# A change to a kernel

A Trainium2 kernel in raw Bass. Each change is traced through the code before it is run; then its result is given, and at the end why.

## The inputs

From the reference program:

~~~python
D_MODEL = 1024
BATCH = 1
SEQ = 512
DEPTH = 2
N_A_LAYERS = DEPTH // 2
N_B_LAYERS = DEPTH - N_A_LAYERS
EPS = 1e-6
A_HEADS = 8
A_DK = 128
A_DV = 256
A_QK_W = A_HEADS * A_DK
A_V_W = A_HEADS * A_DV
A_CONV_CH = 2 * A_QK_W + A_V_W
A_IN_W = A_CONV_CH + A_V_W + 2 * A_HEADS
CONV_W = 4
CHUNK = 64
B_Q_HEADS = 32
B_KV_HEADS = 4
B_GROUP = B_Q_HEADS // B_KV_HEADS
B_HD = 64
B_W = B_Q_HEADS * B_HD
B_KV_W = B_KV_HEADS * B_HD
WINDOW = 128
BLOCK = 128
N_BUCKETS = 32
MAX_DIST = 128
N_MIXERS = 2
POOL_WINDOWS = (2, 4, 8, 16)
N_POOL_GROUPS = len(POOL_WINDOWS)
POOL_GROUP_DIM = D_MODEL // N_POOL_GROUPS
CONV_KERNEL = 31
D_FF = ((8 * D_MODEL // 3 + 255) // 256) * 256
RMS_EPS = 1e-6
LN_EPS = 1e-5
FFN_RESIDUAL_WEIGHT = 0.5
N_POOL_LAYERS = len(range(0, DEPTH, N_MIXERS))
N_CONV_LAYERS = len(range(1, DEPTH, N_MIXERS))
_drawn_inputs = setup_inputs
def setup_inputs(seed=0):
    out = dict(first_inputs(seed))
    for name, value in second_inputs(seed + 1).items():
        if name != "x":
            out[name + "_2"] = value
    return out
def setup_inputs(seed=0):
    import zlib
    import numpy as np
    out = dict(_drawn_inputs(seed))
    spreads = {}
    factors = {'a_norm': 2.756,
     'a_o_gain': 4.891,
     'kv_norm': 8.0,
     'k_gain': 8.0,
     'b_norm': 8.0,
     'b_q_gain': 8.0,
     'b_sinks': 64.0,
     'pool_b_2': 200.0,
     'conv_b_pw1_2': 200.0,
     'conv_b_dw_2': 200.0,
     'conv_ln_b_2': 200.0,
     'conv_b_pw2_2': 200.0,
     'norm_g_2': 8.0,
     'ffn_w_in_2': 4.272,
     'ffn_w_out_2': 4.262,
     'pool_w_2': 2.956,
     'pool_scale_2': 32.184,
     'conv_w_pw1_2': 35.339,
     'conv_w_dw_2': 35.662,
     'conv_ln_g_2': 64.0,
     'conv_w_pw2_2': 26.998}
    for name, (base, spread) in spreads.items():
        noise = np.random.default_rng([zlib.crc32(name.encode()), seed]).standard_normal(out[name].shape)
        drawn = base * np.exp(spread * noise) if base else spread * noise
        out[name] = __import__('jax').numpy.asarray(drawn.astype(out[name].dtype))
    for name, factor in factors.items():
        out[name] = (out[name] * factor).astype(out[name].dtype)
    return out
~~~

## The kernel

This version passes the check below. Parts that the changes do not touch are left out, as marked.

~~~python
import math
from contextlib import ExitStack
import numpy as np
import concourse.bass as bass
from concourse import mybir
F32 = mybir.dt.float32
F32R = mybir.dt.float32r
ACT = mybir.ActivationFunctionType
ALU = mybir.AluOpType
P = 128
D = 1024
T = 512
KC = D // P
TC = T // P
A_HEADS, A_DK, A_DV, TAPS = 8, 128, 256, 4
# ... lines 16 to 19 left out
B_HEADS, B_KV, B_HD = 32, 4, 64
B_W, B_KV_W = B_HEADS * B_HD, B_KV * B_HD
WINDOW = 128
# ... lines 23 to 28 stand in the diff
PE_STEPS = 5
PE_TAPS = SHIFTS * PE_STEPS
POOL_PAD = 8
LEVELS = 5
BK = 32
TILE = 2048
# ... lines 35 to 37 left out
A_TILES = "IIII" + A_BODY * (A_PAIRS - 2) + "IIIIII" + "IIFFOO"
B_STEPS = B_HEADS // 4
B_TILES = "II" + "IIO" * (B_STEPS - 1) + "O"
FF_TILES = "II" + "IIO" * (FF_STEPS - 1) + "O"
TILES = A_TILES + "II" + B_TILES
T_KV = len(A_TILES)
T_B = T_KV + 2
T_FF = [len(TILES)]
TILES += FF_TILES
T_POOL = len(TILES)
# ... lines 48 to 54 left out
T_PW2 = len(TILES)
TILES += "O" * 4
# ... lines 57 to 62 stand in the diff
def in_before(t):
    return 2 * TILES[:t].count("I") + 8 * TILES[:t].count("F")
def out_before(t):
    return 8 * (TILES[:t].count("O") + TILES[:t].count("P"))
def pairs_before(t):
    return TILES[:t].count("O") + TILES[:t].count("F")
def at(f, t, i, period):
    return f(t) if i is None else i * (f(t + period) - f(t)) + f(t)
class Marks:
    def __init__(self, sem, names):
        self.sem, self.names = sem, names
        self.n, self.pos, self.next = len(names), {x: k for k, x in enumerate(names)}, 0
        assert len(self.pos) == self.n
    def begin(self, eng, done=0):
        if done < self.n:
            eng.sem_inc(self.sem, self.n - done)
        self.next = -done
    def done(self, name, ins):
        assert self.names[self.next % self.n] == name, (name, self.names[self.next % self.n])
        self.next += 1
        ins.then_inc(self.sem, 1)
    def wait(self, eng, name, i=0):
        eng.wait_ge(self.sem, i * self.n + (self.n + self.pos[name] + 1))
    def before(self, eng, name, i=0):
        eng.wait_ge(self.sem, i * self.n + (self.pos[name] + 1))
# ... lines 88 to 110 left out
def build(nc, x, a_norm, a_w_in, a_conv, a_A_log, a_dt_bias, a_o_gain, a_w_out, kv_norm, w_kv,
# ... lines 112 to 115 left out
    with ctx:
        def sb(name, shape, dt=F32, into=ctx):
            return into.enter_context(nc.sbuf_tensor(name, shape, dt))
# ... lines 119 to 124 stand in the diff
        w_hi = sb("w_hi", [P, 2, TILE], F32R)
        w_lo = sb("w_lo", [P, 2, TILE], F32R)
        a_hi = sb("a_hi", [P, 2, 2, T], F32R)
        a_lo = sb("a_lo", [P, 2, 2, T], F32R)
# ... lines 129 to 147 left out
        NORM_COLS = 7 * T
        B_COLS = 15688
        with ExitStack() as s:
            n_sq = sb("n_sq", [P, 2, T], into=s)
            n_sum = sb("n_sum", [P, T], into=s)
            n_rb = sb("n_rb", [P, T], into=s)
            n_rstd = sb("n_rstd", [P, T], into=s)
            n_h = sb("n_h", [P, 2, T], into=s)
# ... lines 156 to 204 left out
        with ExitStack() as s:
            sb("below_q", [P, NORM_COLS + 4 * T + 2 * T + T + TC * B_HD + P + 2 * 4 * 2 * P + 9 * 8], into=s)
# ... lines 207 to 215 stand in the diff
            sb("above_b", [P, B_COLS - 4 * T - 4 * TC * 256 - KC - P], into=s)
            band = sb("band", [P, 4, TC, P + 2 * POOL_PAD], into=s)
# ... lines 218 to 225 left out
        with ExitStack() as s:
            sb("below_out", [P, NORM_COLS], into=s)
# ... lines 228 to 233 stand in the diff
        ps = ctx.enter_context(nc.psum_tensor("ps", [P, 8, T], F32))
        raw_loaded = [sem("raw_loaded0"), sem("raw_loaded1")]
        hi_done = sem("hi_done")
        lo_done = sem("lo_done")
        chunk_done = sem("chunk_done")
        in_free = sem("in_free")
        out_free = sem("out_free")
        pair_ready = sem("pair_ready")
        a_hi_ready = sem("a_hi_ready")
# ... lines 243 to 261 left out
        SQUARES_LEFT = {POOL_STAT: (6, 7), 4: (6, 7), LAST_STAT: (7,)}
# ... lines 263 to 268 left out
        def col(name, k):
            c = PARAMS[name] + k
            return cols[:, c:c + 1]
        def cols256(w, c):
            return w[:, c].rearrange("(k p) n -> p k n", p=P)
        def rows256(w, r):
            return w[r, :].rearrange("(k p) n -> p k n", p=P)
        def load(sp, t, src, i=None, period=0):
            sp.wait_ge(lo_done, at(lambda u: u - 2 + SPLIT_CREDIT + 1, t, i, period))
            n = 1024 if len(src.shape) == 3 and src.shape[1] == 2 else 256
            dst = w_raw[:, t % 2].rearrange("p (k n) -> p k n", n=n)
            sp.dma_start(dst, src).then_inc(raw_loaded[t % 2], 16)
        def round_tile(act, t, i=None, period=0):
# ... lines 282 to 291 stand in the diff
                pe.wait_ge(h_ready, h_from + k + 1)
                for c in range(2):
                    w, dst = slice(k * 256 + c * P, k * 256 + c * P + P), ps[:, banks[c]]
# ... lines 295 to 297 left out
                    if k == KC - 1:
                        ins.then_inc(chunk_done, 1)
# ... lines 300 to 303 left out
        def products(dst, terms):
            for k, (wh, wl, xh, xl) in enumerate(terms):
                last = k == len(terms) - 1
                nc.tensor.matmul(dst, wh, xh, start=(k == 0), stop=False)
                nc.tensor.matmul(dst, wh, xl, start=False, stop=False)
# ... lines 309 to 315 stand in the diff
                bank = 2 * ((in_before(t) // 2) % 2)
                pe.wait_ge(in_free, at(in_before, t, i, period) + (IN_CREDIT if all_free else IN_CREDIT - 2))
                if h_from is not None:
                    arriving(pe, h_from, wh, wl, (bank, bank + 1), read, behind)
                    return
                for c in range(2):
                    terms = []
                    for k in range(KC):
                        w = slice(k * 256 + c * P, k * 256 + c * P + P)
                        terms.append((wh[:, w], wl[:, w], h_hi[:, k], h_lo[:, k]))
                    products(ps[:, bank + c], terms).then_inc(chunk_done, 1)
                    if c == 0 and between is not None:
# ... lines 328 to 341 stand in the diff
                src = ps[:, 4 + n % 4]
                if bias is not None:
                    ins = nc.vector.scalar_tensor_tensor(xT[:, n], src, col(bias, n), xT[:, n], ALU.add, ALU.add)
                else:
                    ins = nc.vector.scalar_tensor_tensor(xT[:, n], src, scale, xT[:, n], ALU.mult, ALU.add)
                ins.then_inc(out_free, 1)
                if stat is not None and n >= 2:
                    dve_sum(dve, stat, n - 1)
        def wait_chunk(eng, t, c, i=None, period=0):
            eng.wait_ge(chunk_done, at(chunks_before, t, i, period) + (c + 1 + CHUNK_CREDIT))
        def out_added(eng, t, n):
            eng.wait_ge(out_free, out_before(t) + n + 1 + OUT_CREDIT)
        def in_all_free(eng, t, i=None, period=0):
            eng.wait_ge(in_free, at(in_before, t, i, period) + IN_CREDIT)
        def out_all_free(eng, t, i=None, period=0):
            eng.wait_ge(out_free, at(out_before, t, i, period) + OUT_CREDIT)
        def act_squares(act, m, ready, src=None):
# ... lines 359 to 439 left out
        def dve_h(dve, m, q, gain, prev_tile=None):
# ... lines 441 to 456 left out
        def act_h(act, q, after={}):
# ... lines 458 to 462 left out
        def act_gained(act, m, q, t, gain, last=None):
# ... lines 464 to 497 left out
        ROWS = [slice(BK * n, BK * n + BK) for n in range(4)]
# ... lines 499 to 611 left out
            gates_dve.done("sp", v.tensor_tensor(g["t1"][:], g["t1"][:], g["t3"][:], ALU.add))
# ... lines 613 to 627 left out
        def gate_col(name, i, a):
            return gate[name][:, :, bass.ds(i * 2 + a, 1)]
        def pe_filler(pe, tiles, i=None, period=0, h_from=None):
# ... lines 631 to 637 stand in the diff
                        for _ in range(2 * KC):
                            yield
                        continue
                    if TILES[u] == "F":
                        pe.wait_ge(pair_ready, pairs_before(u) + 1)
                        buf = pairs_before(u) % 2
                        for n in range(8):
                            pe.wait_ge(in_free, in_before(u) + (n - 1 + IN_CREDIT))
# ... lines 646 to 965 left out
        def dve_pair(dve, t, src, i=None, period=0):
# ... lines 967 to 1069 left out
            a_dve.done("u1", v.tensor_tensor(pairs_of(binv_T, BK), mask8(LEVELS), pairs_of(binv_T, BK), ALU.subtract))
# ... lines 1071 to 1494 left out
        def dve_b(dve, j, pp):
# ... lines 1496 to 1559 left out
            else:
                add_chunks(dve, t_out, range(0, 2), i, NB)
# ... lines 1562 to 1602 stand in the diff
            round_tile(act, t + 2)
# ... lines 1604 to 1640 stand in the diff
            split_tile(dve, t + 2)
# ... lines 1642 to 1662 stand in the diff
                split_tile(dve, end + 1)
                dve_gained(dve, q, gain, lambda n: add_chunks(dve, end, (n,), scale=0.5))
            return ending
        def dve_ff_stat(dve, m):
            def ending(end):
                add_chunks(dve, end, range(0, 8), scale=0.5, stat=m)
            return ending
        pool_step, pool_biased, pool_zeroed = sem("pool_step"), sem("pool_biased"), sem("pool_zeroed")
        POOL_BANK = (0, 2, 6, 0)
        pool_consts = sem("pool_consts")
        pool_g_made, pool_g_out = sem("pool_g_made"), sem("pool_g_out")
        def gp_pool_consts(pool):
# ... lines 1675 to 1682 left out
            for g in range(4):
# ... lines 1684 to 1695 left out
                pool.wait_ge(pool_consts, n)
                step(pool.affine_select(out=band[:, g], in_=band[:, g], compare_op=ALU.is_ge, fill=0.0,
                                        base=half - POOL_PAD - 1, pattern=[[0, TC], [1, width_]],
                                        channel_multiplier=-1))
                pool.wait_ge(pool_consts, n)
                own = band[:, g, :, POOL_PAD:POOL_PAD + P]
                step(nc.gpsimd.tensor_tensor(own, own, ident[:].rearrange("p (o q) -> p o q", o=1)
                                             .to_broadcast([P, TC, P]), ALU.subtract))
            return n
# ... lines 1705 to 1711 stand in the diff
                    pe.wait_ge(pool_g_out, 1)
                for c in range(TC):
                    t = slice(c * P, c * P + P)
                    terms = []
# ... lines 1716 to 1720 left out
            def pooled(g):
                pe.wait_ge(pool_g_out, (1, 3, 3, 4)[g])
                for n in (2 * g, 2 * g + 1):
                    pe.wait_ge(out_free, out_before(T_POOL) + (n - 4 + OUT_CREDIT + 1))
# ... lines 1725 to 1731 left out
                    ins.then_inc(chunk_done, 1)
            pe.wait_ge(lo_done, T_POOL + 1 + SPLIT_CREDIT)
            in_all_free(pe, T_POOL)
            by_matrix(0)
            by_matrix(1)
# ... lines 1737 to 1743 stand in the diff
            pooled(1)
# ... lines 1745 to 1769 left out
            def add(n):
                wait_chunk(dve, T_POOL, n)
                dve.wait_ge(pool_biased, n + 1)
                v.scalar_tensor_tensor(xT[:, n], ps[:, 4 + n % 4], col("pool_scale", n), xT[:, n], ALU.mult,
                                       ALU.add).then_inc(out_free, 1)
                if n == 1:
                    split_tile(dve, T_POOL + 1)
# ... lines 1777 to 1789 left out
        glu_scratch = nc.dram_tensor("glu_scratch", [KC, P, GLU_W], F32, kind="Internal").ap()
# ... lines 1791 to 1839 left out
        ln_summed = sem("ln_summed")
# ... lines 1841 to 1847 stand in the diff
                nc.tensor.matmul(dst, wh[:, w], a_lo[:, buf, k], start=False, stop=False)
                ins = nc.tensor.matmul(dst, wl[:, w], a_hi[:, buf, k], start=False, stop=k == 1)
                if k == 1:
                    ins.then_inc(chunk_done, 1)
            pe.wait_ge(out_free, out_before(t) + OUT_CREDIT)
# ... lines 1853 to 1856 left out
            pe.wait_ge(pair_ready, pairs_before(t) + 1)
# ... lines 1858 to 1884 left out
        def act_glu(act, base, i=None):
# ... lines 1886 to 1933 left out
        def dve_glu(dve, base, i=None):
# ... lines 1935 to 2250 left out
        def gain_of(name, first=0):
            return lambda n: (name, first + n)
        block = ctx.enter_context(nc.Block())
        @block.sync
        def _(sp):
# ... lines 2256 to 2287 left out
            def ff(f):
                t, (l, k) = T_FF[f], FF_W[f]
# ... lines 2290 to 2301 stand in the diff
            ff(1)
# ... lines 2303 to 2313 left out
        def _(pool):
# ... lines 2315 to 2325 left out
                               ).then_inc(bias_loaded[pp], 16)
# ... lines 2327 to 2337 stand in the diff
            gp_sums(pool, 4)
# ... lines 2339 to 2347 left out
        def _(act):
# ... lines 2349 to 2369 left out
                    act_b(act, j, pp)
# ... lines 2371 to 2376 stand in the diff
            act_gained(act, 4, 5, T_POOL, gain_of("norm_g", 2 * KC), last=T_FF[1] + 1)
# ... lines 2378 to 2388 left out
        def _(dve):
# ... lines 2390 to 2405 left out
            with dve.Fori(0, B_KV - 1) as j:
                for pp in range(2):
# ... lines 2408 to 2421 stand in the diff
# ... lines 2422 to 2433 left out
            with pe.Fori(0, B_KV - 1) as j:
                for pp in range(2):
# ... lines 2436 to 2441 stand in the diff
# ... lines 2442 to 2451 left out
def kernel(**inputs):
# ... lines 2453 to 2458 left out
    for name in _INS:
        a = _np.ascontiguousarray(inputs[name])
        arrays[f"in_{name}_dram"] = a
        args.append(nc.dram_tensor(f"in_{name}_dram", a.shape, _mybir.dt.from_np(a.dtype), kind="ExternalInput").ap())
# ... lines 2463 to 2466 left out
~~~

## The check

Each version is built for the chip and then run in the instruction-level simulator with its race detector on. The run must end, and the outputs must be finite and agree with the reference within bounds. A version can fail by a data race, a semaphore race, a deadlock, NaN or inf, wrong values, a read of memory that it has not written, or a refusal by the build. The simulator fills memory that was never written with NaN and refuses most reads of bytes that still belong to an earlier tile. The race detector takes semaphore waits and drains, with what follows from them, as order. Queue order serves between TensorE's matmuls and transposes, except in the row-tile case below; on another engine it does not order a compute instruction's write after an earlier compute instruction's read, whatever the distance. It also counts as data races, when nothing orders them, two engines on one PSUM bank and 32-partition quadrant, reads included; two matmuls from different row tiles of one tiling mode into one bank and quadrant; and two Pool instructions in which different Q7 cores both read or both write the same 16 partitions, the cores being counted from each operand's start partition. A wait on an engine's compute instruction covers its earlier compute instructions. Most reads of SBUF or PSUM bytes last written under another tensor's name are refused, padding included.

## Change 1, to the kernel above

~~~diff
--- before.py
+++ after.py
@@ -23,6 +23,8 @@
 BUCKETS, MAX_DIST = 32, 128
 FF = 2816
 FF_STEPS = FF // 256
+HT = T // 2
+PLAIN = 2
 DW = 31
 DW_PAD = DW // 2
 SHIFTS = 4
@@ -57,6 +59,11 @@
 T_FF.append(len(TILES))
 TILES += FF_TILES
 CHUNKS = {"I": 2, "O": 8, "F": 8, "P": 8}
+def weight_slot(t):
+    f = sum(t > first + 4 for first in T_FF)
+    if f and t < T_FF[f - 1] + 2 + 3 * (FF_STEPS - 1):
+        return (T_FF[f - 1] + f - 1) % 2
+    return (t + f) % 2
 CHUNK_CREDIT, SPLIT_CREDIT, IN_CREDIT, OUT_CREDIT = 1, 2, 4, 8
 def chunks_before(t):
     return sum(CHUNKS[k] for k in TILES[:t])
@@ -119,6 +126,8 @@
         def sem(name):
             return ctx.enter_context(nc.semaphore(name))
         xT = sb("xT", [P, KC, T])
+        with ExitStack() as s:
+            mix_late = sb("mix_late", [P, 4, 4, 2, HT], F32R, into=s)
         h_hi = sb("h_hi", [P, KC, T], F32R)
         h_lo = sb("h_lo", [P, KC, T], F32R)
         w_raw = sb("w_raw", [P, 2, TILE])
@@ -207,9 +216,22 @@
             q_hi = sb("q_hi", [P, 2, 2, T], F32R, into=s)
             q_lo = sb("q_lo", [P, 2, T], F32R, into=s)
         with ExitStack() as s:
-            sb("below_c", [P, NORM_COLS], into=s)
-            f_gate = sb("f_gate", [P, 2, T], into=s)
+            sb("below_f", [P, NORM_COLS], into=s)
             f_hid = sb("f_hid", [P, 2, T], into=s)
+            mix_early = sb("mix_early", [P, 3, 4, 2, HT], F32R, into=s)
+            with ExitStack() as s2:
+                sb("below_m", [P, 4 * 2 * T], into=s2)
+                hs_b = sb("hs_b", [P, 4, T], into=s2)
+                mix_t3 = sb("mix_t3", [P, 4, HT], into=s2)
+                hs_a = sb("hs_a", [P, 4, T], into=s2)
+                mix_t2 = sb("mix_t2", [P, 4, HT], into=s2)
+            wg = sb("wg", [P, 7, 2, T], F32R, into=s)
+            wu = sb("wu", [P, 3, 2, T], F32R, into=s)
+        f_gate = n_h
+        mix_t4 = n_sq[:].rearrange("p a (b n) -> p (a b) n", n=HT)
+        mix_s1, mix_s2 = (x[:].rearrange("p (k n) -> p k n", n=P) for x in (n_sum, n_rb))
+        with ExitStack() as s:
+            sb("below_c", [P, NORM_COLS + 4 * T], into=s)
             pool_g = sb("pool_g", [P, 4, TC, 256], into=s)
             pool_bs = sb("pool_bs", [P, KC], into=s)
             pool_zero = sb("pool_zero", [P, P], F32R, into=s)
@@ -228,6 +250,7 @@
             y_tok = sb("y_tok", [P, TC, D], into=s)
         rel_scratch = nc.dram_tensor("rel_scratch", [B_HEADS, 3 * P], F32, kind="Internal").ap()
         rel_band = bass.AP(tensor=rel_scratch.tensor, offset=0, ap=[[3 * P, B_HEADS], [1, P], [1, 2 * P]])
+        band_scratch = nc.dram_tensor("band_scratch", [P, 4 * TC * (P + 2 * POOL_PAD)], F32, kind="Internal").ap()
         gate_scratch = nc.dram_tensor("gate_scratch", [2, A_HEADS, T], F32, kind="Internal").ap()
         gate_rows = [bass.AP(tensor=gate_scratch.tensor, offset=u * A_HEADS * T, ap=[[T, A_HEADS], [0, P], [1, T]])
                      for u in range(2)]
@@ -282,10 +305,10 @@
             act.wait_ge(raw_loaded[t % 2], at(lambda u: 16 * (u // 2 + 1), t, i, period))
             if t >= 2 or i is not None:
                 act.wait_ge(chunk_done, at(lambda u: chunks_before(u - 1) + CHUNK_CREDIT, t, i, period))
-            nc.scalar.activation(w_hi[:, t % 2], w_raw[:, t % 2], ACT.Copy).then_inc(hi_done, 1)
+            nc.scalar.activation(w_hi[:, weight_slot(t)], w_raw[:, t % 2], ACT.Copy).then_inc(hi_done, 1)
         def split_tile(dve, t, i=None, period=0):
             dve.wait_ge(hi_done, at(lambda u: u + 1, t, i, period))
-            nc.vector.tensor_tensor(w_lo[:, t % 2], w_raw[:, t % 2], w_hi[:, t % 2].bitcast(F32),
+            nc.vector.tensor_tensor(w_lo[:, weight_slot(t)], w_raw[:, t % 2], w_hi[:, weight_slot(t)].bitcast(F32),
                                     ALU.subtract).then_inc(lo_done, 1)
         def arriving(pe, h_from, wh, wl, banks, read=None, behind={}):
             for k in range(KC):
@@ -309,7 +332,7 @@
                 m = nc.tensor.matmul(dst, wl, xh, start=False, stop=last)
             return m
         def pe_tile(pe, t, i=None, period=0, h_from=None, all_free=False, between=None, read=None, behind={}):
-            kind, slot = TILES[t], t % 2
+            kind, slot = TILES[t], weight_slot(t)
             pe.wait_ge(lo_done, at(lambda u: u + 1 + SPLIT_CREDIT, t, i, period))
             wh, wl = w_hi[:, slot], w_lo[:, slot]
             if kind == "I":
@@ -328,14 +351,16 @@
                         between()
             else:
                 pe.wait_ge(pair_ready, at(lambda u: pairs_before(u) + 1, t, i, period))
-                buf = pairs_before(t) % 2
-                for n in range(8):
-                    pe.wait_ge(out_free, at(out_before, t, i, period) + (n - 4 + OUT_CREDIT + 1))
-                    terms = []
-                    for k in range(2):
-                        w = slice(k * D + n * P, k * D + n * P + P)
-                        terms.append((wh[:, w], wl[:, w], a_hi[:, buf, k], a_lo[:, buf, k]))
-                    products(ps[:, 4 + n % 4], terms).then_inc(chunk_done, 1)
+                pe_out(pe, t, range(8), i, period)
+        def pe_out(pe, t, ns, i=None, period=0):
+            wh, wl, buf = w_hi[:, weight_slot(t)], w_lo[:, weight_slot(t)], pairs_before(t) % 2
+            for n in ns:
+                pe.wait_ge(out_free, at(out_before, t, i, period) + (n - 4 + OUT_CREDIT + 1))
+                terms = []
+                for k in range(2):
+                    w = slice(k * D + n * P, k * D + n * P + P)
+                    terms.append((wh[:, w], wl[:, w], a_hi[:, buf, k], a_lo[:, buf, k]))
+                products(ps[:, 4 + n % 4], terms).then_inc(chunk_done, 1)
         def add_chunks(dve, t, ns, i=None, period=0, scale=1.0, bias=None, stat=None):
             for n in ns:
                 dve.wait_ge(chunk_done, at(chunks_before, t, i, period) + (n + 1 + CHUNK_CREDIT))
@@ -631,7 +656,7 @@
             def parts():
                 for u in tiles:
                     pe.wait_ge(lo_done, at(lambda w: w + 1 + SPLIT_CREDIT, u, i, period))
-                    wh, wl = w_hi[:, u % 2], w_lo[:, u % 2]
+                    wh, wl = w_hi[:, weight_slot(u)], w_lo[:, weight_slot(u)]
                     if h_from is not None and u == tiles[0]:
                         pe.wait_ge(in_free, in_before(u) + IN_CREDIT - 2)
                         arriving(pe, h_from, wh, wl, (0, 1))
@@ -1562,41 +1587,352 @@
                 split_tile(dve, t + 3, j, NB)
                 add_chunks(dve, t_out, range(2, 8), i, NB)
         f_silu, f_gated = sem("f_silu"), sem("f_gated")
+        band_stored, band_loaded = sem("band_stored"), sem("band_loaded")
+        MIX = (1, 2, 5, 6, 7, 3, 4)
+        MIX_SUMS = (5, 6, 7, 3)
+        STEPS = FF_STEPS - PLAIN
+        mix_sums, mix_hi, mix_lo = sem("mix_sums"), sem("mix_hi"), sem("mix_lo")
+        hs_made, hs_summed, hs_hi, hs_lo = sem("hs_made"), sem("hs_summed"), sem("hs_hi"), sem("hs_lo")
+        mix_pe = Marks(sem("mix_pe"), ["g1", "g2", "g5", "g6", "u1", "u2", "g7", "u6", "u5", "g3", "g4", "u7", "u3", "u4"])
+        mix_act = Marks(sem("mix_act"), ["p1g", "p5g", "u2g", "p1u", "u2u", "p5u", "s22", "s0", "s21"])
+        mix_dve = Marks(sem("mix_dve"), ["c11g", "c11u", "c22g", "c12g", "c22u", "h22", "c12u", "h0"])
+        MIX_BANK = {"g": {1: 0, 6: 0, 7: 0, 4: 0, 2: 1, 5: 3, 3: 3}, "u": {1: 2, 6: 2, 7: 2, 4: 2, 2: 1, 5: 1, 3: 1}}
+        def half_bank(b):
+            return ps[:, b, 0:HT]
+        def step_at(f, s):
+            return f * STEPS + s - PLAIN
+        def step_tile(f, s, u):
+            return T_FF[f] + 2 + 3 * (s - 1) + "guo".index(u)
+        def corner(t, r, c):
+            raw = w_raw[:, t % 2].rearrange("p (j k i n) -> p j i k n", j=2, i=2, n=P)
+            return raw[:, c, r]
+        def mix_weight(t, x):
+            return {1: lambda: corner(t, 0, 0), 2: lambda: corner(t, 0, 1), 5: lambda: mix_s1, 6: lambda: mix_s2,
+                    7: lambda: corner(t, 1, 0), 3: lambda: corner(t, 0, 1), 4: lambda: corner(t, 1, 1)}[x]()
+        def mix_slot(f, u, x):
+            q = MIX.index(x)
+            if u == "g":
+                parts = wg[:, q, 0], wg[:, q, 1]
+            elif q < 4:
+                w, c = 1 - weight_slot(T_FF[f]), slice(q * T, q * T + T)
+                parts = w_hi[:, w, c], w_lo[:, w, c]
+            else:
+                parts = wu[:, q - 4, 0], wu[:, q - 4, 1]
+            return [p.rearrange("p (k n) -> p k n", n=P) for p in parts]
+        def mix_input(x):
+            q = MIX.index(x)
+            return mix_early[:, q] if q < 3 else mix_late[:, q - 3]
+        def pe_mix(pe, f, s, u, x):
+            i, t, q = step_at(f, s), step_tile(f, s, u), MIX.index(x)
+            if q == 6:
+                pe.wait_ge(lo_done, t + 1 + SPLIT_CREDIT)
+            else:
+                pe.wait_ge(mix_lo, 6 * (2 * i + "gu".index(u)) + q + 1)
+            if s == PLAIN:
+                pe.wait_ge(hs_lo, 7 * f + q + 1)
+            name = f"{u}{x}"
+            if name == "g1":
+                in_all_free(pe, t)
+            elif x in (6, 7):
+                mix_act.wait(pe, f"{'p1' if x == 6 else 'u2'}{u}", i)
+            elif x == 3:
+                mix_act.wait(pe, f"p5{u}", i)
+            elif x == 4:
+                mix_dve.wait(pe, f"c22{u}", i)
+            elif name in ("u2", "u5"):
+                mix_dve.wait(pe, "c11g" if name == "u2" else "c11u", i)
+            wh, wl = mix_slot(f, u, x)
+            dst, src, first = half_bank(MIX_BANK[u][x]), mix_input(x), x in (1, 2, 5)
+            for k in range(4):
+                mm = lambda w, part, start, stop: nc.tensor.matmul(dst, w[:, k], src[:, k, part], start=start, stop=stop,
+                                                                   skip_group_check=not first)
+                ins = mm(wh, 0, first and k == 0, False)
+                if name == "u7" and k == 0:
+                    ins.then_inc(chunk_done, 4)
+                mm(wh, 1, False, False)
+                ins = mm(wl, 0, False, k == 3)
+            mix_pe.done(name, ins)
         def pe_ff(pe, f, m, q):
             t = T_FF[f]
             pe_tile(pe, t, h_from=8 * q, all_free=True)
             pe_sums(pe, m, t)
             pe_tile(pe, t + 1, between=lambda: pe_spread(pe, m))
-            with pe.Fori(0, FF_STEPS // 2) as i:
-                for r in range(2):
-                    for k in range(3):
-                        pe_tile(pe, t + 2 + 3 * r + k, i, 6)
+            for s in range(1, PLAIN):
+                for u in "guo":
+                    pe_tile(pe, step_tile(f, s, u))
+            for s in range(PLAIN, FF_STEPS):
+                for u, x in (("g", 1), ("g", 2), ("g", 5), ("g", 6), ("u", 1), ("u", 2), ("g", 7), ("u", 6), ("u", 5),
+                             ("g", 3), ("g", 4), ("u", 7)):
+                    pe_mix(pe, f, s, u, x)
+                to = step_tile(f, s, "o")
+                pe.wait_ge(lo_done, to + 1 + SPLIT_CREDIT)
+                pe.wait_ge(pair_ready, pairs_before(to) + 1)
+                pe_out(pe, to, range(0, 3))
+                pe_mix(pe, f, s, "u", 3)
+                pe_mix(pe, f, s, "u", 4)
+                pe_out(pe, to, range(3, 8))
             pe_tile(pe, t + 2 + 3 * (FF_STEPS - 1))
-        def f_count(f, s, c, i=None):
-            n = 2 * (FF_STEPS * f + s) + c + 1
-            return n if i is None else i * 4 + n
-        def ff_silu(act, t, c, i=None):
-            act.wait_ge(in_free, at(in_before, t, i, 6) + (c + 1 + IN_CREDIT))
+        def f_count(f, s, c):
+            return 2 * (PLAIN * f + s) + c + 1
+        def ff_silu(act, t, c):
+            act.wait_ge(in_free, in_before(t) + (c + 1 + IN_CREDIT))
             nc.scalar.activation(f_gate[:, c], f_gate[:, c], ACT.Silu).then_inc(f_silu, 1)
-        def gp_gated(pool, f, s, i=None):
+        def gp_gated(pool, f, s, c):
+            pool.wait_ge(f_silu, f_count(f, s, c))
+            nc.gpsimd.tensor_tensor(f_gate[:, c], f_gate[:, c], n_rstd[:], ALU.mult).then_inc(f_gated, 1)
+        def gp_step(pool, f, s, u):
+            tt, t, j = nc.gpsimd.tensor_tensor, step_tile(f, s, u), 2 * step_at(f, s) + "gu".index(u)
+            pool.wait_ge(raw_loaded[t % 2], 16 * (t // 2 + 1))
+            if j:
+                pool.wait_ge(mix_lo, 6 * (j - 1) + 3)
+            tt(mix_s1, corner(t, 1, 0), corner(t, 1, 1), ALU.add).then_inc(mix_sums, 1)
+            if j:
+                pool.wait_ge(mix_lo, 6 * (j - 1) + 4)
+            pool.wait_ge(mix_sums, 4 * j + 1)
+            tt(mix_s2, mix_s1, corner(t, 0, 0), ALU.subtract).then_inc(mix_sums, 1)
+            tt(corner(t, 1, 0), corner(t, 0, 0), corner(t, 1, 0), ALU.subtract).then_inc(mix_sums, 1)
+            pool.wait_ge(mix_lo, 6 * j + 2)
+            pool.wait_ge(mix_sums, 4 * j + 2)
+            tt(corner(t, 0, 1), corner(t, 0, 1), mix_s2, ALU.subtract).then_inc(mix_sums, 1)
+        def gp_ff(pool, f):
+            tt = nc.gpsimd.tensor_tensor
+            left, right = slice(0, HT), slice(HT, T)
             for c in range(2):
-                pool.wait_ge(f_silu, f_count(f, s, c, i))
-                nc.gpsimd.tensor_tensor(f_gate[:, c], f_gate[:, c], n_rstd[:], ALU.mult).then_inc(f_gated, 1)
-        def gp_ff(pool, f):
-            gp_gated(pool, f, 0)
-            with pool.Fori(0, FF_STEPS // 2) as i:
-                for r in range(2):
-                    gp_gated(pool, f, 1 + r, i)
-        def ff_round(act, f, t, i=None):
+                gp_gated(pool, f, 0, c)
+            pool.wait_ge(hs_made, 8 * f + 8)
+            tt(mix_t3[:], hs_b[:, :, right], hs_a[:, :, right], ALU.subtract).then_inc(hs_summed, 1)
+            pool.wait_ge(hs_summed, 4 * f + 1)
+            tt(hs_a[:, :, right], hs_a[:, :, right], hs_a[:, :, left], ALU.subtract).then_inc(hs_summed, 1)
+            gp_gated(pool, f, 1, 0)
+            pool.wait_ge(hs_summed, 4 * f + 2)
+            tt(mix_t2[:], hs_b[:, :, right], hs_a[:, :, right], ALU.subtract).then_inc(hs_summed, 1)
+            gp_gated(pool, f, 1, 1)
+            pool.wait_ge(hs_summed, 4 * f + 3)
+            tt(mix_t4, hs_b[:, :, left], mix_t2[:], ALU.subtract).then_inc(hs_summed, 1)
+            for s in range(PLAIN, FF_STEPS):
+                gp_step(pool, f, s, "g")
+                gp_step(pool, f, s, "u")
+        def ff_round(act, f, t):
             for c in range(2):
-                act.wait_ge(in_free, at(in_before, t, i, 6) + (c + 3 + IN_CREDIT))
-                buf = a_buf(f, t)
-                nc.scalar.activation(a_hi[:, buf, c], f_hid[:, c], ACT.Copy).then_inc(a_hi_ready, 1)
+                act.wait_ge(in_free, in_before(t) + (c + 3 + IN_CREDIT))
+                nc.scalar.activation(a_hi[:, a_buf(f, t), c], f_hid[:, c], ACT.Copy).then_inc(a_hi_ready, 1)
         def a_tile(f, t):
             s = (t - T_FF[f] + 1) // 3
             return T_FF[f] + 4 + 3 * s if s < FF_STEPS - 1 else T_FF[f] + 2 + 3 * (FF_STEPS - 1)
         def a_buf(f, t):
             return pairs_before(a_tile(f, t)) % 2
+        def act_mix(act, f, s, u, *xs):
+            i, t = step_at(f, s), step_tile(f, s, u)
+            j = 2 * i + "gu".index(u)
+            for x in xs:
+                q = MIX.index(x)
+                if q == 0:
+                    act.wait_ge(raw_loaded[t % 2], 16 * (t // 2 + 1))
+                if x in MIX_SUMS:
+                    act.wait_ge(mix_sums, 4 * j + MIX_SUMS.index(x) + 1)
+                mix_pe.before(act, f"{u}{x}", i)
+                if s == PLAIN and q >= 4:
+                    act.wait_ge(hs_lo, 7 * f + 7)
+                elif s == PLAIN and u == "u":
+                    act.wait_ge(chunk_done, chunks_before(step_tile(f, PLAIN - 1, "o")) + CHUNK_CREDIT)
+                nc.scalar.activation(mix_slot(f, u, x)[0], mix_weight(t, x), ACT.Copy).then_inc(hi_done if q == 6 else mix_hi, 1)
+        def dve_mix(dve, f, s, u, *xs):
+            t = step_tile(f, s, u)
+            j = 2 * step_at(f, s) + "gu".index(u)
+            for x in xs:
+                q = MIX.index(x)
+                if q == 6:
+                    dve.wait_ge(hi_done, t + 1)
+                else:
+                    dve.wait_ge(mix_hi, 6 * j + q + 1)
+                hi, lo = mix_slot(f, u, x)
+                nc.vector.tensor_tensor(lo, mix_weight(t, x), hi.bitcast(F32), ALU.subtract
+                                        ).then_inc(lo_done if q == 6 else mix_lo, 1)
+        HS = {1: lambda: hs_a[:, :, 0:HT], 2: lambda: hs_b[:, :, 0:HT], 5: lambda: hs_a[:, :, HT:T], 6: lambda: mix_t2[:],
+              7: lambda: mix_t3[:], 3: lambda: hs_b[:, :, HT:T], 4: lambda: mix_t4}
+        HS_SUM = {7: 1, 5: 2, 6: 3, 4: 4}
+        def act_hs(act, f, *xs):
+            for x in xs:
+                if x in HS_SUM:
+                    act.wait_ge(hs_summed, 4 * f + HS_SUM[x])
+                else:
+                    act.wait_ge(hs_made, 8 * f + 8)
+                if x == 6:
+                    act.wait_ge(chunk_done, chunks_before(step_tile(f, PLAIN - 1, "o")) + CHUNK_CREDIT)
+                nc.scalar.activation(mix_input(x)[:, :, 0], HS[x](), ACT.Copy).then_inc(hs_hi, 1)
+        def dve_hs(dve, f, *xs):
+            for x in xs:
+                dve.wait_ge(hs_hi, 7 * f + MIX.index(x) + 1)
+                into = mix_input(x)
+                nc.vector.tensor_tensor(into[:, :, 1], HS[x](), into[:, :, 0].bitcast(F32), ALU.subtract).then_inc(hs_lo, 1)
+        def mix_out_round(act, f, s):
+            t = step_tile(f, s, "o")
+            act.wait_ge(raw_loaded[t % 2], 16 * (t // 2 + 1))
+            act.wait_ge(chunk_done, chunks_before(t - 2) + CHUNK_CREDIT)
+            nc.scalar.activation(w_hi[:, weight_slot(t)], w_raw[:, t % 2], ACT.Copy).then_inc(hi_done, 1)
+        def act_step(act, f, s):
+            i, fn, m = step_at(f, s), nc.scalar.activation, mix_act.done
+            pe_done = lambda name: mix_pe.wait(act, name, i)
+            def weights(u, *xs, of=1):
+                if s + of < FF_STEPS:
+                    act_mix(act, f, s + of, u, *xs)
+            first = s == PLAIN
+            if not first:
+                mix_out_round(act, f, s)
+            pe_done("g1")
+            m("p1g", fn(f_gate[:, 0, 0:HT], half_bank(0), ACT.Copy))
+            if first:
+                weights("u", 5, 6, of=0)
+            else:
+                weights("g", 1, 2, 5)
+            pe_done("g5")
+            m("p5g", fn(f_gate[:, 1, HT:T], half_bank(3), ACT.Copy))
+            pe_done("g6")
+            m("u2g", fn(f_gate[:, 0, HT:T], half_bank(0), ACT.Copy))
+            if first:
+                weights("u", 7, of=0)
+            else:
+                weights("g", 6)
+            pe_done("u1")
+            act.wait_ge(pair_ready, pairs_before(step_tile(f, s, "o")) + 1)
+            m("p1u", fn(f_hid[:, 0, 0:HT], half_bank(2), ACT.Copy))
+            if first:
+                weights("u", 3, 4, of=0)
+                mix_out_round(act, f, s)
+            else:
+                weights("g", 7)
+            pe_done("u6")
+            m("u2u", fn(f_hid[:, 0, HT:T], half_bank(2), ACT.Copy))
+            pe_done("u5")
+            m("p5u", fn(f_hid[:, 1, HT:T], half_bank(1), ACT.Copy))
+            mix_dve.wait(act, "c22g", i)
+            m("s22", fn(f_gate[:, 1, HT:T], f_gate[:, 1, HT:T], ACT.Silu))
+            if first:
+                weights("g", 1, 2)
+            else:
+                weights("u", 1, 2, 5)
+            mix_dve.wait(act, "c12g", i)
+            m("s0", fn(f_gate[:, 0], f_gate[:, 0], ACT.Silu))
+            pe_done("g4")
+            m("s21", fn(f_gate[:, 1, 0:HT], half_bank(0), ACT.Silu))
+            if first:
+                weights("g", 5, 6, 7, 3, 4)
+                weights("u", 1, 2)
+            else:
+                weights("g", 3, 4)
+                weights("u", 6, 7)
+                weights("u", 3)
+            if s == FF_STEPS - 1:
+                round_tile(act, step_tile(f, s, "o") + 1)
+            buf = pairs_before(step_tile(f, s, "o") + (3 if s < FF_STEPS - 1 else 1)) % 2
+            mix_dve.wait(act, "h0", i)
+            fn(a_hi[:, buf, 0], f_hid[:, 0], ACT.Copy).then_inc(a_hi_ready, 1)
+            if first:
+                weights("u", 5, 6, 7, 3, 4)
+            else:
+                weights("u", 4)
+            act.wait_ge(in_free, in_before(step_tile(f, s, "g")) + 4 + IN_CREDIT)
+            mix_dve.wait(act, "h22", i)
+            fn(a_hi[:, buf, 1], f_hid[:, 1], ACT.Copy).then_inc(a_hi_ready, 1)
+        def dve_step(dve, f, s):
+            i, v, m = step_at(f, s), nc.vector, mix_dve.done
+            pe_done = lambda name: mix_pe.wait(dve, name, i)
+            act_done = lambda name: mix_act.wait(dve, name, i)
+            own = lambda name: mix_dve.wait(dve, name, i)
+            to = step_tile(f, s, "o")
+            gate = lambda r, c: f_gate[:, r, c * HT:c * HT + HT]
+            hid = lambda r, c: f_hid[:, r, c * HT:c * HT + HT]
+            def weights(u, *xs, of=1):
+                if s + of < FF_STEPS:
+                    dve_mix(dve, f, s + of, u, *xs)
+            def add(*ns):
+                add_chunks(dve, to, ns, scale=0.5)
+            first = s == PLAIN
+            if not first:
+                split_tile(dve, to)
+            pe_done("g2")
+            act_done("p1g")
+            m("c11g", v.tensor_tensor(gate(0, 0), half_bank(1), gate(0, 0), ALU.add))
+            if first:
+                weights("u", 5, 6, 7, of=0)
+            else:
+                weights("g", 1, 2, 5, 6)
+            pe_done("u2")
+            act_done("p1u")
+            m("c11u", v.tensor_tensor(hid(0, 0), half_bank(1), hid(0, 0), ALU.add))
+            if first:
+                weights("u", 3, 4, of=0)
+            pe_done("g7")
+            act_done("p5g")
+            m("c22g", v.tensor_tensor(gate(1, 1), half_bank(0), gate(1, 1), ALU.add))
+            if first:
+                split_tile(dve, to)
+            else:
+                weights("g", 7)
+                weights("u", 1, 2)
+            pe_done("g3")
+            act_done("u2g")
+            m("c12g", v.tensor_tensor(gate(0, 1), half_bank(3), gate(0, 1), ALU.add))
+            if first:
+                weights("g", 1, 2)
+            else:
+                weights("u", 5)
+                weights("g", 3, 4)
+            pe_done("u7")
+            act_done("p5u")
+            m("c22u", v.tensor_tensor(hid(1, 1), half_bank(2), hid(1, 1), ALU.add))
+            own("c22u")
+            act_done("s22")
+            m("h22", v.tensor_tensor(hid(1, 1), hid(1, 1), gate(1, 1), ALU.mult))
+            if first:
+                weights("g", 5, 6)
+            else:
+                weights("u", 6)
+            add(0)
+            if first:
+                weights("g", 7)
+            else:
+                weights("u", 7)
+            add(1, 2)
+            if s == FF_STEPS - 1:
+                split_tile(dve, to + 1)
+            pe_done("u3")
+            act_done("u2u")
+            m("c12u", v.tensor_tensor(hid(0, 1), half_bank(1), hid(0, 1), ALU.add))
+            own("c12u")
+            act_done("s0")
+            m("h0", v.tensor_tensor(f_hid[:, 0], f_hid[:, 0], f_gate[:, 0], ALU.mult))
+            if first:
+                weights("g", 3)
+            else:
+                weights("u", 3)
+            pe_done("u4")
+            act_done("s21")
+            v.tensor_tensor(hid(1, 0), half_bank(2), gate(1, 0), ALU.mult).then_inc(in_free, 4)
+            t_next = to + (3 if s < FF_STEPS - 1 else 1)
+            base, buf = pairs_before(t_next), pairs_before(t_next) % 2
+            def low(d):
+                dve.wait_ge(a_hi_ready, 2 * base + d + 1)
+                return v.tensor_tensor(a_lo[:, buf, d], f_hid[:, d], a_hi[:, buf, d].bitcast(F32), ALU.subtract)
+            low(0)
+            if first:
+                weights("g", 4)
+            else:
+                weights("u", 4)
+            add(3)
+            low(1).then_inc(pair_ready, 1)
+            if first:
+                weights("u", 1)
+            add(4)
+            if first:
+                weights("u", 2)
+            add(5)
+            if first:
+                weights("u", 5, 6)
+            add(6)
+            if first:
+                weights("u", 7, 3, 4)
+            add(7)
         def act_ff(act, f, m):
             t = T_FF[f]
             act_root(act, m)
@@ -1604,37 +1940,42 @@
             for c in range(2):
                 ff_silu(act, t, c)
             ff_round(act, f, t)
-            with act.Fori(0, FF_STEPS // 2) as i:
-                for r in range(2):
-                    u = t + 2 + 3 * r
-                    round_tile(act, u + 1, i, 6)
-                    ff_silu(act, u, 0, i)
-                    round_tile(act, u + 2, i, 6)
-                    ff_silu(act, u, 1, i)
-                    round_tile(act, u + 3, i, 6)
-                    ff_round(act, f, u, i)
+            u = t + 2
+            round_tile(act, u + 1)
+            ff_silu(act, u, 0)
+            if f == 0:
+                act.wait_ge(band_stored, 16)
+            act_hs(act, f, 1, 2)
+            round_tile(act, u + 2)
+            ff_silu(act, u, 1)
+            act_mix(act, f, PLAIN, "g", 1, 2)
+            act_hs(act, f, 5)
+            act_hs(act, f, 6, 7, 3, 4)
+            ff_round(act, f, u)
+            act_mix(act, f, PLAIN, "g", 5, 6, 7, 3, 4)
+            act_mix(act, f, PLAIN, "u", 1, 2)
+            for s in range(PLAIN, FF_STEPS):
+                act_step(act, f, s)
             end = t + 2 + 3 * (FF_STEPS - 1)
             if end + 1 < len(TILES):
                 round_tile(act, end + 1)
-        def ff_scale(dve, t, c, i=None):
-            wait_chunk(dve, t, c, i, 6)
+        def ff_scale(dve, t, c):
+            wait_chunk(dve, t, c)
             nc.vector.tensor_tensor(f_gate[:, c], ps[:, c], n_rstd[:], ALU.mult).then_inc(in_free, 1)
-        def ff_product(dve, f, t, s, i=None):
-            n = pairs_before(a_tile(f, t))
-            dve.wait_ge(pair_ready, n if i is None else i * 2 + n)
+        def ff_product(dve, f, t, s):
+            dve.wait_ge(pair_ready, pairs_before(a_tile(f, t)))
             for c in range(2):
-                wait_chunk(dve, t + 1, c, i, 6)
-                dve.wait_ge(f_gated, f_count(f, s, c, i))
+                wait_chunk(dve, t + 1, c)
+                dve.wait_ge(f_gated, f_count(f, s, c))
                 nc.vector.tensor_tensor(f_hid[:, c], f_gate[:, c], ps[:, 2 + c], ALU.mult).then_inc(in_free, 1)
-        def ff_pair(dve, f, t, i=None):
+        def ff_pair(dve, f, t):
             u = a_tile(f, t)
             base, buf = pairs_before(u), pairs_before(u) % 2
             for d in range(2):
-                n = 2 * base + d + 1
-                dve.wait_ge(a_hi_ready, n if i is None else i * 4 + n)
+                dve.wait_ge(a_hi_ready, 2 * base + d + 1)
                 ins = nc.vector.tensor_tensor(a_lo[:, buf, d], f_hid[:, d], a_hi[:, buf, d].bitcast(F32), ALU.subtract)
             ins.then_inc(pair_ready, 1)
-        def dve_ff(dve, f, m, ending):
+        def dve_ff(dve, f, m, gain, ending):
             t = T_FF[f]
             split_tile(dve, t + 1)
             dve_widen(dve, m)
@@ -1642,21 +1983,43 @@
             dve_copied(dve, m)
             for c in range(2):
                 ff_scale(dve, t, c)
+            if f == 0:
+                dve.wait_ge(band_stored, 16)
+            for n in range(KC):
+                into = (hs_a if n < 4 else hs_b)[:, n % 4]
+                nc.vector.scalar_tensor_tensor(into, xT[:, n], col(*gain(n)), n_rstd[:], ALU.mult, ALU.mult
+                                               ).then_inc(hs_made, 1)
             ff_product(dve, f, t, 0)
             ff_pair(dve, f, t)
-            with dve.Fori(0, FF_STEPS // 2) as i:
-                for r in range(2):
-                    u = t + 2 + 3 * r
-                    split_tile(dve, u + 1, i, 6)
-                    ff_scale(dve, u, 0, i)
-                    ff_scale(dve, u, 1, i)
-                    split_tile(dve, u + 2, i, 6)
-                    ff_product(dve, f, u, 1 + r, i)
-                    add_chunks(dve, u + 2, range(0, 2), i, 6, scale=0.5)
-                    split_tile(dve, u + 3, i, 6)
-                    add_chunks(dve, u + 2, range(2, 4), i, 6, scale=0.5)
-                    ff_pair(dve, f, u, i)
-                    add_chunks(dve, u + 2, range(4, 8), i, 6, scale=0.5)
+            u = t + 2
+            split_tile(dve, u + 1)
+            ff_scale(dve, u, 0)
+            dve_hs(dve, f, 1, 2)
+            ff_scale(dve, u, 1)
+            split_tile(dve, u + 2)
+            dve_mix(dve, f, PLAIN, "g", 1, 2)
+            dve_hs(dve, f, 5)
+            ff_product(dve, f, u, 1)
+            add = lambda *ns: add_chunks(dve, u + 2, ns, scale=0.5)
+            dve_hs(dve, f, 6)
+            add(0)
+            dve_hs(dve, f, 7)
+            add(1)
+            dve_hs(dve, f, 3)
+            add(2)
+            dve_hs(dve, f, 4)
+            add(3)
+            ff_pair(dve, f, u)
+            dve_mix(dve, f, PLAIN, "g", 5)
+            add(4)
+            dve_mix(dve, f, PLAIN, "g", 6, 7)
+            add(5)
+            dve_mix(dve, f, PLAIN, "g", 3, 4)
+            add(6)
+            dve_mix(dve, f, PLAIN, "u", 1, 2)
+            add(7)
+            for s in range(PLAIN, FF_STEPS):
+                dve_step(dve, f, s)
             ending(t + 2 + 3 * (FF_STEPS - 1))
         def dve_ff_next(dve, q, gain):
             def ending(end):
@@ -1705,7 +2068,7 @@
         POOL_CONSTS = 4 + sum((2 << g) - 1 for g in range(4)) + 4 * (TC + 2)
         def pe_pool(pe, q):
             mm = nc.tensor.matmul
-            wh, wl = w_hi[:, T_POOL % 2], w_lo[:, T_POOL % 2]
+            wh, wl = w_hi[:, weight_slot(T_POOL)], w_lo[:, weight_slot(T_POOL)]
             def by_matrix(g):
                 pe.wait_ge(h_ready, 8 * q + 2 * g + 2)
                 if g == 3:
@@ -1737,7 +2100,7 @@
             out_all_free(pe, T_POOL)
             pe_sums(pe, POOL_STAT, T_POOL, bank=4)
             by_matrix(2)
-            pe.wait_ge(pool_consts, POOL_CONSTS)
+            pe.wait_ge(band_loaded, 16)
             pe.wait_ge(pool_zeroed, 1)
             pooled(0)
             by_matrix(3)
@@ -1841,7 +2204,7 @@
         def pe_first_out(pe):
             t = T_PW2
             pe.wait_ge(lo_done, t + 1 + SPLIT_CREDIT)
-            wh, wl, buf = w_hi[:, t % 2], w_lo[:, t % 2], pairs_before(t) % 2
+            wh, wl, buf = w_hi[:, weight_slot(t)], w_lo[:, weight_slot(t)], pairs_before(t) % 2
             def half(n, k):
                 w, dst = slice(k * D + n * P, k * D + n * P + P), ps[:, 4 + n % 4]
                 nc.tensor.matmul(dst, wh[:, w], a_hi[:, buf, k], start=k == 0, stop=False)
@@ -2290,12 +2653,11 @@
                 w_in, w_out = ffn_w_in[l, k], ffn_w_out[l, k]
                 load(sp, t, cols256(w_in, slice(0, 256)))
                 load(sp, t + 1, cols256(w_in, slice(FF, FF + 256)))
-                with sp.Fori(0, FF_STEPS // 2) as i:
-                    for r in range(2):
-                        u = t + 2 + 3 * r
-                        load(sp, u, cols256(w_in, bass.ds(i * 512 + 256 * (r + 1), 256)), i, 6)
-                        load(sp, u + 1, cols256(w_in, bass.ds(i * 512 + (FF + 256 * (r + 1)), 256)), i, 6)
-                        load(sp, u + 2, rows256(w_out, bass.ds(i * 512 + 256 * r, 256)), i, 6)
+                for k in range(1, FF_STEPS):
+                    c = 256 * k
+                    load(sp, step_tile(f, k, "g"), cols256(w_in, slice(c, c + 256)))
+                    load(sp, step_tile(f, k, "u"), cols256(w_in, slice(FF + c, FF + c + 256)))
+                    load(sp, step_tile(f, k, "o"), rows256(w_out, slice(c - 256, c)))
                 load(sp, end_of(f), rows256(w_out, slice(FF - 256, FF)))
             ff(0)
             load(sp, T_POOL, pool_w[0].rearrange("g (k p) n -> p (g k) n", p=P))
@@ -2327,11 +2689,17 @@
             for pp in range(2):
                 bias_load(0, pp)
             assert gp_pool_consts(pool) == POOL_CONSTS
+            pool.wait_ge(pool_consts, POOL_CONSTS)
+            flat_band = band[:].rearrange("p g c q -> p (g c q)")
+            pool.dma_start(band_scratch, flat_band).then_inc(band_stored, 16)
             with pool.Fori(1, B_KV) as j:
                 for pp in range(2):
                     bias_load(j, pp)
             gp_sums(pool, 2)
             gp_ff(pool, 0)
+            pool.wait_ge(band_stored, 16)
+            mix_pe.wait(pool, "u4", STEPS - 1)
+            pool.dma_start(flat_band, band_scratch).then_inc(band_loaded, 16)
             pool.wait_ge(stat_ready, 3)
             nc.gpsimd.memset(pool_zero[:].bitcast(F32), 0.0).then_inc(pool_zeroed, 1)
             gp_sums(pool, POOL_STAT)
@@ -2371,6 +2739,7 @@
             for pp in range(2):
                 act_b(act, B_KV - 1, pp)
             act_gained(act, 2, 3, T_B_END - 1, gain_of("norm_g", 0), last=T_FF[0] + 1)
+            mix_act.begin(act)
             act_ff(act, 0, 2)
             act_gained(act, POOL_STAT, 4, end_of(0), gain_of("norm_g", KC), last=T_POOL + 1)
             act_pool(act, 4)
@@ -2408,14 +2777,15 @@
                     dve_b(dve, j, pp)
             for pp in range(2):
                 dve_b(dve, B_KV - 1, pp)
-            dve_ff(dve, 0, 2, dve_ff_next(dve, 4, gain_of("norm_g", KC)))
+            mix_dve.begin(dve)
+            dve_ff(dve, 0, 2, gain_of("norm_g", 0), dve_ff_next(dve, 4, gain_of("norm_g", KC)))
             dve_pool(dve, 5, gain_of("norm_g", 2 * KC))
-            dve_ff(dve, 1, 4, dve_ff_next(dve, 6, gain_of("norm_g", 3 * KC)))
-            dve_ff(dve, 2, 5, dve_ff_next(dve, 7, gain_of("norm_g", 4 * KC)))
+            dve_ff(dve, 1, 4, gain_of("norm_g", 2 * KC), dve_ff_next(dve, 6, gain_of("norm_g", 3 * KC)))
+            dve_ff(dve, 2, 5, gain_of("norm_g", 3 * KC), dve_ff_next(dve, 7, gain_of("norm_g", 4 * KC)))
             ln_dve.begin(dve)
             dve.sem_inc(taps_added, 2)
             dve_conv(dve, 7)
-            dve_ff(dve, 3, 8, dve_ff_stat(dve, 9))
+            dve_ff(dve, 3, 8, gain_of("norm_g", 5 * KC), dve_ff_stat(dve, 9))
             dve_last(dve, LAST_STAT)
         @block.tensor
         def _(pe):
@@ -2436,6 +2806,7 @@
                     pe_b(pe, j, pp)
             for pp in range(2):
                 pe_b(pe, B_KV - 1, pp)
+            mix_pe.begin(pe)
             pe_ff(pe, 0, 2, 3)
             pe_pool(pe, 4)
             pe_ff(pe, 1, 4, 5)
~~~

### Trace

1. The diff in order.
- Constants `HT`, `PLAIN`; `weight_slot(t)` replaces `t % 2` for `w_hi`/`w_lo`, while `w_raw` keeps `t % 2`.
- `mix_late` is laid over `h_hi`/`h_lo`. `mix_early`, `hs_a`, `hs_b`, `mix_t2`, `mix_t3`, `wg` and `wu` are laid over the region that holds `band`. `f_gate` becomes `n_h`; `n_sq`, `n_sum` and `n_rb` are reused.
- `band_scratch` saves `band` in DRAM (`band_stored`, `band_loaded`).
- `pe_out` is split out of `pe_tile`.
- FF steps 2 to 10 become a seven-product scheme on half banks 0 to 3, with `mix_sums`, `mix_hi`, `mix_lo`, `hs_*` and Marks `mix_pe`, `mix_act`, `mix_dve`.
- The Fori loops are unrolled on sync, PE, ACT, DVE and Pool.

2. Space and overlap. Counted from the end of NORM_COLS, f_hid is 1024 columns, mix_early 6144, wg 7168 and wu 3072, ending at 17408. `band` spans 15688 to 15688 + 2304 = 17992, so the region does not grow past band. hs_b and mix_t3 fall on wg q = 4 to 6; hs_a and mix_t2 fall on wu. Does a weight land on hs bytes still to be read? `if s == PLAIN and q >= 4: act.wait_ge(hs_lo, 7 * f + 7)` stops it. Band bytes are protected by the `band_stored` waits on DVE and ACT, and the reload follows `mix_pe.wait(pool, "u4", STEPS - 1)`. What else lies there later (conv buffers) is in lines left out.

3. weight_slot. Call A the slot of T_FF[f]. Tiles +0 to +4 alternate A, 1-A, A, 1-A, A. Tiles +5 to +31 use A, and +32 gets (t+f+1) % 2 = 1-A. The u weights with q < 4 use slot 1-A. Can round_tile(+32) overwrite them early? It waits on `chunks_before` of o(10), met by the +4 on u7's first matmul. That follows u1, u2, u6 and u5 on PE, which the TensorE skill page says complete in program order. No overlap there.

4. Algebra. S1 = A21+A22, S2 = S1-A11, S3 = A11-A21 and S4 = A12-S2. T1, T2 and T3 agree, and mix_t4 = B21-T2 carries the minus sign of product 4. C12 of the gate is gate(0,1) = P1+P6 plus bank 3 = P5+P3; C21 is bank 0 after P1, P6, P7 and P4. The values are consistent.

5. PSUM. Bank 0 takes g1, then g6 after p1g, g7 after u2g, g4 after c22g. Bank 1 takes g2, u2 after c11g, u5 after c11u, u3 after p5u. Bank 2 takes u1, u6 after p1u, u7 after u2u, u4 after c22u. Bank 3 takes g5, then g3 after p5g. Each reader waits on a mix_pe name, and the next step's g1 waits for the in_free +4 issued after s21. No two engines meet on one bank.

6. Counting of mix_lo in steady steps. DVE order is g1 g2 g5 g6 g7 u1 u2 u5 g3 u6 u7 u3, so g3 is the 9th, yet PE's g3 waits for only 6. PE has already run u5, which waits for 12i+9. The nominal gap is covered by that earlier wait.

7. Pool order in gp_step. Third op writes corner(1,0), read by the first; `pool.wait_ge(mix_sums, 4 * j + 1)` lies between. Fourth overwrites corner(0,1), still needed by product 2, so it has `pool.wait_ge(mix_lo, 6 * j + 2)`. This makes ACT's x = 3 rounding depend on DVE having finished the lo parts of x = 1 and 2 of the same tile. Does every step's issue order respect that?

8. Preparation of step 2 (f = 0, j = 0 and 1). ACT issues g 1,2, then 5,6,7,3,4, then u 1,2. DVE issues g 1,2 early and u 1,2 between add(6) and add(7) of o(1), before dve_step(2). In the first step ACT rounds u 5,6, then 7, then 3,4. DVE's u1 and u2 lo have brought mix_lo to 8 = 6·1+2 by then, so Pool's fourth op runs. mix_lo reaches 12 after u3. Nothing blocks.

9. Preparation of step 3 inside step 2 (`first` true), j = 2 for g and 3 for u. ACT's tail is:
`weights("g", 5, 6, 7, 3, 4)`, `weights("u", 1, 2)`, wait h0, a_hi[.,0], then `if first: weights("u", 5, 6, 7, 3, 4)`, and only afterwards `fn(a_hi[:, buf, 1], ...)` with its a_hi_ready increment.
DVE's tail is: h0, weights g3, the in_free product, `low(0)`, weights g4, add(3), `low(1).then_inc(pair_ready, 1)`, and only then `weights("u", 1)`, add(4), `weights("u", 2)`.

10. Numbers for that tail. After DVE's g3, mix_lo = 12 + 6 = 18; g4 raises lo_done instead. ACT's u x = 3 waits for mix_sums ≥ 4·3 + 4 = 16. Pool's first three ops of j = 3 need mix_lo ≥ 15 and ≥ 16, both met, and bring mix_sums to 15. The fourth waits for mix_lo ≥ 6·3 + 2 = 20, so it needs DVE's u1 and u2 lo.

11. Can DVE reach them? They follow `low(1)`, which executes `dve.wait_ge(a_hi_ready, 2 * base + 1 + 1)`. The second a_hi_ready of this pair comes from the a_hi[.,1] activation, queued on ACT behind u x = 3. The engine queues are in order (the Trainium skill's TensorE page calls ACT and DVE strict FIFO), so ACT does not pass the blocked rounding. The cycle is: ACT u3 → Pool fourth op → DVE u2 lo → DVE low(1) → ACT a_hi[.,1] → behind ACT u3.

12. Is there another supplier? mix_lo is raised only by dve_mix, mix_sums only by gp_step, and a_hi_ready for this pair only by act_step. No initial credit exists on them (`begin` covers only the mix_* Marks). The steady branch differs: ACT issues u 6,7,3 before h0, DVE has done u 1,2 after c22g, and only u 4 stands before a_hi[.,1]. The cycle belongs to the first step alone.

13. Does anything stop the run earlier? Up to that point, steps 2 to 8 show no unordered access: f_hid is guarded by the pair_ready wait before p1u, f_gate by the h0 and in_free waits, and xT by the chunk_done chain through pair_ready. New operands are SBUF for Pool, and each DVE addition has at most one PSUM input.

14. Forecast: the run should stall in FF 0, step 2, with ACT, Pool and DVE each waiting on the next, on every schedule. PE would then starve waiting for pair_ready. A race in unseen lines is possible but less certain than this cycle.

Verdict before the run: it deadlocks (chance of passing: 4 in 100).

### Result

The version deadlocked.

~~~text
DeadlockException: Deadlock detected!
simulate(): machine quiescent with 52 timeline(s) still parked — deadlock:
  core 0 I-17293: parked on SemWait { wait: SyncWait { sync_type: semaphore, id: 171, ant_name: Some("mix_act"), wait_mode: sem_ge_imm, wait_value: Some(19), wait_reg: None }, receive_overhead_ns: 29 }
  core 0 I-17311
~~~

## Trying a fix

Trace steps 9 to 12 found it. `mix_act` at 19 is `p1g` for i = 1 (1·9 + 9 + 0 + 1), the wait before PE's g6 of FF step 3. ACT is held at u x = 3 of step 2's tail and never reaches it. The second timeline's wait is cut.

~~~diff
--- before.py
+++ after.py
@@ -1829,5 +1829,5 @@
             fn(a_hi[:, buf, 0], f_hid[:, 0], ACT.Copy).then_inc(a_hi_ready, 1)
             if first:
-                weights("u", 5, 6, 7, 3, 4)
+                weights("u", 5, 6, 7)
             else:
                 weights("u", 4)
@@ -1835,4 +1835,6 @@
             mix_dve.wait(act, "h22", i)
             fn(a_hi[:, buf, 1], f_hid[:, 1], ACT.Copy).then_inc(a_hi_ready, 1)
+            if first:
+                weights("u", 3, 4)
         def dve_step(dve, f, s):
             i, v, m = step_at(f, s), nc.vector, mix_dve.done
~~~

The a_hi[1] rounding now precedes u x = 3, so `low(1)` passes, u1 and u2 raise mix_lo to 20, and Pool's fourth operation releases ACT. The u 5, 6, 7 roundings need only 13 to 15 of mix_sums. Increment order and totals stay the same. Recounted steady steps close no cycle. What remains is a race or a wrong value in the later steps, or where `f_gate = n_h` and the overlays meet left-out lines. Chance of passing: 66 in 100.

The patched version passed the check.

The run confirms that `low(1)` passes once the second `a_hi` rounding precedes u x = 3; the patched version was not run on a chip. The patch cures the cycle and keeps the seven-product scheme. It gives up only issuing the `first` roundings of u 3 and 4 ahead of `a_hi[:, buf, 1]`. The steady branch needs no change: there u 3 stands before `h0`, and its suppliers do not wait for this pair.

## Why change 1 failed

The rule is that a prefetch on an in-order queue must not stand before an increment that its own supplier needs. It comes from the code's waits and the Trainium skill's TensorE page, which makes ScalarE and VectorE strict FIFO. Before the change, `round_tile` waited only for `raw_loaded` and `chunk_done`, so no Pool sum stood before `ff_round`. A chip would hang too, by the same waits; that is not run.

The trace in hindsight. The forecast of a deadlock was right, and by the true cause. Steps 10 and 11 hold, and so does step 12's contrast: in the steady branch `weights("u", 3)` stands before the `h0` wait and DVE's u 1,2 come after `c22g`. Step 12 leaves out that u 1,2 bring the steady count only to seven of the eight that Pool's fourth operation waits for. DVE's u 5 after `c12g` supplies the eighth, and it does not wait for this pair either.

Step 14 is false in "PE would then starve waiting for pair_ready". All the g weights for step 3 are done, `in_free` has its +4, and add(3) frees the last output bank. PE therefore runs g1, g2 and g5 of step 3 and stops at `g6`, before `u1` or that step's `pair_ready`.

Step 2 left later users of the region to left-out lines. The patched version's passing run settles the race left open in step 14, for the simulator only.

To carry over. When a first iteration gets its own order of prefetch work on several engines, write out each queue for that branch and follow every wait to the instruction that raises it. Check that no prefetch stands in front of the increment which its own supplier is waiting for.
